# A change to a kernel

A Trainium2 kernel in raw Bass. Each change is traced through the code before it is run; then its result is given, and at the end why.

## The inputs

From the reference program:

~~~python
D_MODEL = 1024
BATCH = 1
SEQ = 512
DEPTH = 2
N_MEM = 256
N_HEADS = 4
HEAD_DIM = 64
BRANCH_W = N_HEADS * HEAD_DIM
N_BRANCH = 5
ROPE_THETA = 500000.0
ROT_64 = 16
ROT_32 = 8
Q_BLOCK = 128
IDX_HEADS = 8
IDX_DIM = 32
TOPK_MAX = 256
MOBA_BLOCK = 256
MOBA_TOPK = 3
MOBA_Q_CHUNK = 64
DIFF_DIM = 32
Q_LORA = 256
KV_LORA = 128
MLA_NOPE = 64
MLA_ROPE = 32
MLA_V = 64
DN_ALPHA = (2 * DEPTH) ** 0.25
DN_BETA = (8 * DEPTH) ** -0.25
LN_EPS = 1e-5
RMS_EPS = 1e-6
IN_LAYOUT = (
    ("a_q", BRANCH_W), ("a_k", BRANCH_W), ("a_v", BRANCH_W),
    ("i_q", IDX_HEADS * IDX_DIM), ("i_k", IDX_DIM), ("i_w", IDX_HEADS),
    ("b_q", BRANCH_W), ("b_k", BRANCH_W), ("b_v", BRANCH_W),
    ("c_q", BRANCH_W), ("c_k", BRANCH_W), ("c_v", BRANCH_W),
    ("d_cq", Q_LORA), ("d_ckv", KV_LORA), ("d_kr", MLA_ROPE),
    ("e_q", BRANCH_W),
    ("z", N_BRANCH * BRANCH_W),
    ("g", N_BRANCH * D_MODEL),
)
IN_WIDTH = sum(s for _, s in IN_LAYOUT)
def setup_inputs(seed: int = 0) -> dict:
    key = jax.random.key(seed)
    ks = jax.random.split(key, 16)
    f32 = jnp.float32
    def nrm(k, shape, scale):
        return jax.random.normal(k, shape, f32) * scale
    return {
        "x": nrm(ks[0], (BATCH, SEQ, D_MODEL), 1.0),
        "mem": nrm(ks[1], (BATCH, N_MEM, D_MODEL), 1.0),
        "ln0_g": 1.0 + nrm(ks[2], (D_MODEL,), 0.02),
        "ln0_b": nrm(ks[3], (D_MODEL,), 0.02),
        "w_in": nrm(ks[4], (DEPTH, D_MODEL, IN_WIDTH), D_MODEL ** -0.5),
        "mla_q_norm": 1.0 + nrm(ks[5], (DEPTH, Q_LORA), 0.02),
        "w_uq": nrm(ks[6], (DEPTH, Q_LORA, N_HEADS * (MLA_NOPE + MLA_ROPE)), Q_LORA ** -0.5),
        "mla_kv_norm": 1.0 + nrm(ks[7], (DEPTH, KV_LORA), 0.02),
        "w_ukv": nrm(ks[8], (DEPTH, KV_LORA, N_HEADS * (MLA_NOPE + MLA_V)), KV_LORA ** -0.5),
        "diff_lam": nrm(ks[9], (DEPTH, 4, DIFF_DIM), 0.1),
        "diff_norm": 1.0 + nrm(ks[10], (DEPTH, 2 * DIFF_DIM), 0.02),
        "w_mem_kv": nrm(ks[11], (DEPTH, D_MODEL, 2 * BRANCH_W), D_MODEL ** -0.5),
        "w_branch": nrm(ks[12], (DEPTH, N_BRANCH, BRANCH_W, D_MODEL), BRANCH_W ** -0.5 * DN_BETA),
        "w_out": nrm(ks[13], (DEPTH, D_MODEL, D_MODEL), D_MODEL ** -0.5 * DN_BETA),
        "ln_g": 1.0 + nrm(ks[14], (DEPTH, D_MODEL), 0.02),
        "ln_b": nrm(ks[15], (DEPTH, D_MODEL), 0.02),
    }
def setup_inputs(seed=0):
    import zlib
    import numpy as np
    out = dict(_drawn_inputs(seed))
    spreads = {}
    factors = {'mem': 7.104,
     'ln0_g': 2.775,
     'ln0_b': 2.668,
     'mla_q_norm': 8.0,
     'w_uq': 5.112,
     'mla_kv_norm': 8.0,
     'w_ukv': 3.924,
     'diff_lam': 8.0,
     'diff_norm': 8.0,
     'w_mem_kv': 6.735}
    for name, (base, spread) in spreads.items():
        noise = np.random.default_rng([zlib.crc32(name.encode()), seed]).standard_normal(out[name].shape)
        drawn = base * np.exp(spread * noise) if base else spread * noise
        out[name] = __import__('jax').numpy.asarray(drawn.astype(out[name].dtype))
    for name, factor in factors.items():
        out[name] = (out[name] * factor).astype(out[name].dtype)
    return out
~~~

## The kernel

This version passes the check below. Parts that the changes do not touch are left out, as marked.

~~~python
from contextlib import ExitStack
import numpy as np
import concourse.bass as bass
from concourse import mybir
F32 = mybir.dt.float32
F32R = mybir.dt.float32r
ALU = mybir.AluOpType
ACT = mybir.ActivationFunctionType
AX = mybir.AxisListType
P = 128
D = 1024
T = 512
DEPTH = 2
NT = T // P
KD = D // P
MEM = 256
NH = 4
HD = 64
BW = NH * HD
N_BRANCH = 5
IH, ID = 8, 32
TOPK = min(256, T // 4)
ROUNDS = TOPK // 8
QL, KVL = 256, 128
MR = 32
# ... lines 26 to 41 left out
SCALE = {"A": HD ** -0.5, "B": HD ** -0.5, "C": (HD // 2) ** -0.5, "D": (HD + MR) ** -0.5, "E": HD ** -0.5}
# ... lines 43 to 51 left out
for _b in "ABCDE":
    for _c in range(2):
        CHUNKS[f"g{_b}{_c}"] = [(OFF["g"] + BRANCH[_b] * D + _c * 512, 512)]
WIDTH = {c: sum(w for _, w in r) for c, r in CHUNKS.items()}
WIDTH["O0"] = WIDTH["O1"] = 512
ORDER = ["IX", "E", "A1", "A0", "gE0", "gE1", "B1", "B0", "gA0", "gA1", "C0", "C1", "D0", "D1",
         "gB0", "gB1", "gC0", "gC1", "gD0", "gD1", "O0", "O1"]
LAG_T, LAG_V = 2, 3
# ... lines 60 to 70 stand in the diff
    groups = [(c, kh, t, part) for c in ORDER for kh in range(2) for t in range(NT) for part in range(2)]
    at = {g: i for i, g in enumerate(groups)}
    extra = [[] for _ in groups]
    def spread(steps, first, last):
        a, b = at[first + (0,)], at[last + (1,)]
        for i, s in enumerate(steps):
            extra[a + (i * (b - a + 1)) // len(steps)].extend(s)
    halves = [(c, kh) for c in ORDER for kh in range(2)]
    for i in range(1, len(halves)):
        c, kh = halves[i - 1]
        extra[at[(c, kh, 0, 0)]].append(("split",) + halves[i])
        if c[0] == "g" and kh == 0:
            extra[at[(c, 0, 1, 0)]].append(("splitb", c))
    start = [("mkv",), ("split", ORDER[0], 0), ("xj", 0, 0), ("xj", 0, 1), ("xj", 1, 0), ("xj", 1, 1)]
    extra[at[(ORDER[0], 0, 0, 1)]] += [("xj", 2, 0), ("xj", 2, 1)]
# ... lines 86 to 110 stand in the diff
    spread(att_steps("D"), ("gC0", 0, 1), ("gC1", 1, 3))
    spread(tiles("yj", "D"), ("gD0", 0, 0), ("gD0", 0, 3))
    spread([[("mj", t, 0), ("mj", t, 1)] for t in range(2)], ("gD1", 1, 2), ("gD1", 1, 3))
    extra[at[("O0", 0, 0, 1)]] += [("mj", 2, 0), ("mj", 2, 1)]
    extra[at[("O0", 0, 1, 1)]] += [("mj", 3, 0), ("mj", 3, 1)]
    extra[at[("O1", 1, 1, 1)]] += [("l1", 0)]
    extra[at[("O1", 1, 2, 1)]] += [("l1", 1), ("l2", 0)]
    extra[at[("O1", 1, 3, 1)]] += [("l1", 2), ("l2", 1), ("l1", 3), ("l2", 2), ("l2", 3)]
    steps = list(start)
    for g, more in zip(groups, extra):
        steps.append(("grp",) + g)
        steps += more
    return steps
# ... lines 124 to 130 stand in the diff
        if c[0] == "g":
# ... lines 132 to 138 stand in the diff
assert len(LOADS) % NRAW == 0 and len(SPLITS) % NW == 0
C_MASK, C_ID = 0, T
C_ROPE = C_ID + P
R64, R32, RM = 0, 32, 48
ROPE_W = 48 + 2 * MR
C_LAM = C_ROPE + NT * ROPE_W
C_EPS = C_LAM + 2 * DEPTH
C_RE = C_EPS + 2
C_N = C_RE + 1
# ... lines 148 to 170 left out
        self.sem, self.n, self.base, self.known = sem, 0, 0, known
    def step(self, key, by=1):
        self.n += by
        self.known.setdefault(key, self.n - self.base if key[0] != "first" else self.n)
        return by
# ... lines 176 to 181 left out
    def at(self, layer, key):
        if key[0] == "first":
            return self.known.get(key, 1)
        return self.known.get("ahead", 0) + layer * self.known.get("per_layer", 0) + self.known.get(key, 1)
def build(nc, known, x, mem, ln0_g, ln0_b, w_in, mla_q_norm, w_uq, mla_kv_norm, w_ukv, diff_lam,
          diff_norm, w_mem_kv, w_branch, w_out, ln_g, ln_b, consts, out):
    with ExitStack() as ctx:
        def sb(name, shape, dt=F32):
            return ctx.enter_context(nc.sbuf_tensor(name, shape, dt))
        def tally(name):
            return Tally(ctx.enter_context(nc.semaphore(name)), known.setdefault(name, {}))
        X = sb("residual", [P, NT, D])
        XTH = sb("stationary_head", [P, KD, T], F32R)
        XTL = sb("stationary_rest", [P, KD, T], F32R)
        RAW = sb("raw_weights", [P, NRAW, 4 * 512])
# ... lines 197 to 200 left out
        ST = sb("staged_features", [P, NT, 512])
        VZ = sb("values_and_gates", [P, 2, NT, 512])
        KC = sb("mla_keys", [P, 2, NH, HD + MR])
        QK = sb("queries_keys_T", [P, 4, T])
        QK2 = sb("queries_keys_T2", [P, 4, T])
        M = sb("merged", [P, NT, D])
# ... lines 207 to 211 left out
        SC_W = [0, 0, 2 * P, 5 * P]
        SC = sb("index_scores", [P, 9 * P])
        IW = sb("index_weights", [P, NT, IH])
        LN_IN = VZ[:, 0, :, :].rearrange("p t n -> p (t n)")
# ... lines 216 to 219 left out
        PRM_N = QL + KVL + HD + 4 * ID
        PRM = sb("layer_norms", [P, PRM_N])
        CN = sb("consts_sb", [P, C_N])
        JNK = KC[:].rearrange("p a h c -> p (a h c)")[:, 0:QL]
        DS = sb("vector_scratch", [P, 512])
        DF = sb("diff_out", [P, BW])
        NMX = sb("max_of_scores", [P, 4])
        RS = sb("row_sums", [P, 2, 8])
        RI = sb("reciprocals", [P, 8])
        SS = sb("norm_sums", [P, 16])
        BN = sb("norm_stats", [P, 16])
        LAM = sb("lambdas", [P, 8])
        DN = sb("diff_norm_scaled", [P, HD])
        TOP = sb("top_eight", [P, 8])
        G = [ctx.enter_context(nc.psum_tensor(f"product{i}", [P, 512], F32)) for i in range(NT)]
        U = ctx.enter_context(nc.psum_tensor("branch_product", [P, 512], F32))
        S = ctx.enter_context(nc.psum_tensor("scores", [P, 512], F32))
# ... lines 237 to 243 stand in the diff
        ln_in = tally("first_norm_loaded")
        stored = tally("stored")
        gemm = tally("product_done")
        u_done = tally("branch_product_done")
        s_done = tally("scores_done")
        t_done = tally("transposes_done")
        v_done = tally("context_done")
        m_done = tally("small_products_done")
        head = tally("head_split")
        act_out = tally("activated_ready")
        copied = tally("product_copied")
        exped = tally("probabilities_ready")
        moved = tally("transposed_moved")
        rooted = tally("root_ready")
# ... lines 258 to 261 left out
        gated = tally("gates_ready")
        roped = tally("rotated")
        final = tally("branch_tile_ready")
        rest = tally("rest_of_stationary")
        summed = tally("squares_summed")
        residual = tally("residual_added")
        v_chain = tally("vector_step")
# ... lines 269 to 275 stand in the diff
            for c in mine:
                c.layer(layer)
        ident = CN[:, C_ID:C_ID + P]
        def mask(w):
            return CN[:, C_MASK + T - w:C_MASK + T]
        def rope(t, off, half):
            at = C_ROPE + t * ROPE_W + off
            return CN[:, at:at + 2 * half], CN[:, at + 2 * half:at + 3 * half], CN[:, at + 3 * half:at + 4 * half]
        def raw_slot(item):
            return LOADS.index(item) % NRAW
# ... lines 286 to 290 left out
        def unit(b, u):
            per = 8 if b == "C" else 4
            t, j = u // per, u % per
            return t, j, MEM if b == "E" else (t + 1) * P
# ... lines 295 to 297 left out
            same = [s for s in PLAN if s[0] == key_step[0]]
            i = same.index(key_step)
            return same[i - 1] if i else None
        block = ctx.enter_context(nc.Block())
        @block.sync
# ... lines 303 to 315 stand in the diff
                        old, Lo = LOADS[i - NRAW], L
                    elif L > 0:
                        old, Lo = LOADS[len(LOADS) - NRAW + i], L - 1
                    else:
                        old, Lo = None, 0
                    if old is None:
                        pass
                    elif old[0] == "mk":
# ... lines 324 to 341 stand in the diff
                                     w_mem_kv[L, item[1] * 512:(item[1] + 1) * 512, :].rearrange("(k p) n -> p k n", p=P)).then_inc(sem.sem, sem.step(item, 16))
                    elif item[0] == "wb":
                        b, c = BRANCH[item[1][1]], int(item[1][2])
                        sp.dma_start(RAW[:, s, 0:1024].rearrange("p (k n) -> p k n", k=2),
                                     w_branch[L, b, :, c * 512:(c + 1) * 512].rearrange("(k p) n -> p k n", p=P)).then_inc(sem.sem, sem.step(item, 16))
                    elif item[0] == "du":
# ... lines 348 to 356 stand in the diff
                                     w_out[L, kh * 512:(kh + 1) * 512, c * 512:(c + 1) * 512].rearrange("(k p) n -> p k n", p=P)).then_inc(sem.sem, sem.step(item, 16))
                    else:
                        c, kh = item
                        view = half_view(RAW, s, c)
                        at, ranges = 0, CHUNKS[c]
                        for j, (c0, w) in enumerate(ranges):
                            key = item if j == len(ranges) - 1 else ("part", c, kh)
                            sp.dma_start(view[:, :, at:at + w],
                                         w_in[L, kh * 512:(kh + 1) * 512, c0:c0 + w].rearrange("(k p) n -> p k n", p=P)).then_inc(sem.sem, sem.step(key, 16))
                            at += w
            for t in range(NT):
                sp.wait_ge(normed.sem, normed.at(DEPTH - 1, ("t", t)))
                sp.dma_start(out[0, t * P:(t + 1) * P, :], X[:, t, :]).then_inc(stored.sem, stored.step(("first", t), 16))
            sp.wait_ge(stored.sem, stored.at(0, ("first", NT - 1)))
        @block.gpsimd
        def _(pool):
            def offset(L, t, key, b):
                pool.wait_ge(gained.sem, gained.at(L, key))
                nc.gpsimd.tensor_tensor(X[:, t, :], X[:, t, :], b, ALU.add).then_inc(normed.sem, normed.step(key))
# ... lines 376 to 385 stand in the diff
                        sw, sr, n = w_slot(*item), raw_slot(item), 4 * WIDTH[item[0]]
                        nc.gpsimd.tensor_tensor(WL[:, sw, 0:n], RAW[:, sr, 0:n], WH[:, sw, 0:n].bitcast(F32),
                                                ALU.subtract).then_inc(lo_done.sem, lo_done.step(item))
                    elif step[0] == "splitb":
                        item = ("wb", step[1])
                        pool.wait_ge(head.sem, head.at(L, item))
                        sr = raw_slot(item)
                        nc.gpsimd.tensor_tensor(WBL[:].rearrange("p k n -> p (k n)"), RAW[:, sr, 0:1024],
                                                WBH[:].rearrange("p k n -> p (k n)").bitcast(F32),
                                                ALU.subtract).then_inc(lo_done.sem, lo_done.step(item))
        @block.tensor
        def _(pe):
            freed = {}
            def claim(bank):
                if bank in freed:
                    c, L, key = freed.pop(bank)
# ... lines 402 to 406 left out
            pe.wait_ge(first_in.sem, first_in.at(0, ("first", "c")))
            pe.wait_ge(mem_in.sem, mem_in.at(0, ("first", "m")))
# ... lines 409 to 412 left out
                last.then_inc(t_done.sem, t_done.step(("first", "mem", j)))
                freed[f"G{j}"] = (moved, 0, ("first", j))
            for L in range(DEPTH):
                new_layer([gemm, u_done, s_done, t_done, v_done, m_done], L)
                for step in PLAN:
                    kind = step[0]
                    if kind == "grp":
                        _, c, kh, t, part = step
# ... lines 421 to 458 left out
                    elif kind == "mkv":
# ... lines 460 to 463 left out
                                pe.wait_ge(moved.sem, moved.at(0, ("first", j)))
                        for kh in range(2):
                            rw = raw[raw_slot(("mk", kh))]
                            pe.wait_ge(rw.sem, rw.at(L, ("mk", kh)))
# ... lines 468 to 479 left out
                    elif kind in ("xj", "mj"):
                        _, t, j = step
# ... lines 482 to 485 left out
                                pe.wait_ge(normed.sem, normed.at(0, ("first", t)))
# ... lines 487 to 490 left out
                            pe.wait_ge(used.sem, used.at(L, ("gD1", t)))
# ... lines 492 to 509 left out
                            pe.wait_ge(copied.sem, copied.at(L, ("E", t)))
                            src, n, w = VZ[:, 1, t, :], 2, P
                        elif kind == "ixj":
                            pe.wait_ge(roped.sem, roped.at(L, ("IX", t)))
# ... lines 514 to 518 left out
                            pe.wait_ge(gated.sem, gated.at(L, ("D0", t)))
# ... lines 520 to 533 left out
                    elif kind == "du":
# ... lines 535 to 537 left out
                        if t == 0:
                            rw = raw[raw_slot(("du", 0))]
                            pe.wait_ge(rw.sem, rw.at(L, ("du", 0)))
                        pe.wait_ge(moved.sem, moved.at(L, ("cj", t)))
# ... lines 542 to 549 left out
                    elif kind == "I":
                        _, t, h = step
                        claim("U")
                        if h == 0:
                            pe.wait_ge(moved.sem, moved.at(L, ("ixj", t)))
# ... lines 555 to 558 left out
                    elif kind == "S":
                        _, b, u = step
# ... lines 561 to 582 left out
                    elif kind == "T":
                        _, b, u = step
# ... lines 585 to 591 left out
                    elif kind == "V":
                        _, b, u = step
# ... lines 594 to 610 left out
        def _(act):
            th_n = [0]
            th_users = []
            def th_slot(L, key):
                n = th_n[0]
                if n >= 2:
                    Lo, ko = th_users[n - 2]
# ... lines 618 to 621 left out
            def copy(dst, src, scale=1.0):
                return nc.scalar.activation(dst, src, ACT.Copy, scale=scale)
            def chain(ins):
                ins.then_inc(a_chain.sem, a_chain.step(("n",)))
                act.wait_ge(a_chain.sem, a_chain.n)
            def normalize(L, t, key):
# ... lines 628 to 633 stand in the diff
                nc.scalar.activation(SS[:, 12 + t:13 + t], BN[:, 4 * t + 1:4 * t + 2], ACT.Sqrt,
                                     bias=CN[:, C_EPS:C_EPS + 1]).then_inc(rooted.sem, rooted.step(("first", t)))
                normalize(0, t, ("first", t))
            for j in range(4):
                act.wait_ge(t_done.sem, t_done.at(0, ("first", "mem", j)))
                copy(MEMT[:, 2 * j:2 * j + 2, :], G[j][:].rearrange("p (k n) -> p k n", k=2)).then_inc(moved.sem, moved.step(("first", j)))
            for L in range(DEPTH):
                new_layer([head, act_out, copied, exped, moved, rooted, scaled, a_chain], L)
                for step in PLAN:
                    kind = step[0]
                    if kind == "split":
                        item = step[1:]
                        rw = raw[raw_slot(item)]
# ... lines 647 to 654 left out
                    elif kind == "splitb":
                        item = ("wb", step[1])
                        rw = raw[raw_slot(item)]
# ... lines 658 to 662 left out
                            act.wait_ge(u_done.sem, u_done.at(L - 1, ("gD1", NT - 1)))
# ... lines 664 to 672 left out
                    elif kind in ("xj", "mj"):
                        _, t, j = step
# ... lines 675 to 677 left out
                    elif kind == "yj":
                        _, b, t = step
# ... lines 680 to 708 left out
                    elif kind == "I":
                        _, t, h = step
# ... lines 711 to 714 left out
                    elif kind == "S":
                        _, b, u = step
                        t, j, w = unit(b, u)
                        act.wait_ge(masked.sem, masked.at(L, (b, u)))
                        nc.scalar.activation(SM[:, u % 2, 0:w], SM[:, u % 2, 0:w], ACT.Exp, bias=NMX[:, u % 2:u % 2 + 1],
                                             scale=SCALE[b], accum_out=RS[:, t % 2, j:j + 1]).then_inc(exped.sem, exped.step((b, u)))
                    elif kind == "T":
                        _, b, u = step
# ... lines 723 to 735 stand in the diff
                            continue
                        if c in ("A0", "B0", "C0"):
                            act.wait_ge(gemm.sem, gemm.at(L, (c, 1, t)))
                            copy(ST[:, t, :], G[t][:]).then_inc(copied.sem, copied.step((c, t)))
                        elif c == "IX":
                            act.wait_ge(gemm.sem, gemm.at(L, (c, 1, t)))
                            copy(IW[:, t, :], G[t][:, 288:296], scale=(IH * ID) ** -0.5).then_inc(copied.sem, copied.step(("iw", t)))
                            copy(ST[:, t, 0:288], G[t][:, 0:288]).then_inc(copied.sem, copied.step((c, t)))
                        elif c in ("E", "A1", "B1", "C1", "D1"):
                            s = th_slot(L, (c, t))
                            act.wait_ge(gemm.sem, gemm.at(L, (c, 1, t)))
                            z0 = 0 if c == "D1" else BW
                            nc.scalar.activation(TH[:, s, 0:BW], G[t][:, z0:z0 + BW], ACT.Tanh, scale=0.5).then_inc(act_out.sem, act_out.step((c, t)))
                            if c != "D1":
                                copy(VZ[:, vz(c[0]), t, 0:BW], G[t][:, 0:BW]).then_inc(copied.sem, copied.step((c, t)))
                        elif c == "D0":
                            if t == 0:
                                act.wait_ge(summed.sem, summed.at(L, ("lam",)))
                                nc.scalar.activation(LAM[:, 2:4], LAM[:, 0:2], ACT.Exp).then_inc(rooted.sem, rooted.step(("lam",)))
                            act.wait_ge(gemm.sem, gemm.at(L, (c, 1, t)))
                            copy(ST[:, t, 384:416], G[t][:, 384:416]).then_inc(copied.sem, copied.step((c, t)))
                            chain(nc.scalar.activation(JNK, G[t][:, 0:QL], ACT.Square, accum_out=SS[:, 8:9]))
                            chain(nc.scalar.activation(JNK[:, 0:KVL], G[t][:, QL:QL + KVL], ACT.Square, accum_out=SS[:, 9:10]))
                            if t > 0:
                                act.wait_ge(gated.sem, gated.at(L, ("D0", t - 1)))
                            nc.scalar.activation(SS[:, 10:11], SS[:, 8:9], ACT.Sqrt, scale=1.0 / QL,
                                                 bias=CN[:, C_RE:C_RE + 1]).then_inc(rooted.sem, rooted.step(("cq", t)))
                            nc.scalar.activation(SS[:, 11:12], SS[:, 9:10], ACT.Sqrt, scale=1.0 / KVL,
                                                 bias=CN[:, C_RE:C_RE + 1]).then_inc(rooted.sem, rooted.step(("D0", t)))
                        elif c[0] == "g":
                            s = th_slot(L, (c, t))
                            act.wait_ge(gemm.sem, gemm.at(L, (c, 1, t)))
                            nc.scalar.activation(TH[:, s, :], G[t][:], ACT.Tanh, scale=0.5).then_inc(act_out.sem, act_out.step((c, t)))
                        elif c == "O1":
                            act.wait_ge(summed.sem, summed.at(L, ("ln", t)))
                            nc.scalar.activation(SS[:, 12 + t:13 + t], BN[:, 4 * t + 1:4 * t + 2], ACT.Sqrt,
                                                 bias=CN[:, C_EPS + 1:C_EPS + 2]).then_inc(rooted.sem, rooted.step(("ln", t)))
        @block.vector
        def _(dve):
            th_n = [0]
            latest = []
            def note(tally, key):
                latest[:] = [tally, tally.n + 1]
                return tally.step(key)
# ... lines 780 to 782 left out
            def chain(ins):
                ins.then_inc(v_chain.sem, v_chain.step(("n",)))
                dve.wait_ge(v_chain.sem, v_chain.n)
            def rotate(xv, heads, half, t, off, ticks):
                cc, sn, sp_ = rope(t, off, half)
                r = DS[:, 0:heads * 2 * half].rearrange("p (h r) -> p h r", h=heads)
                chain(nc.vector.tensor_tensor(r[:, :, 0:half], xv[:, :, half:2 * half],
                                              sn.unsqueeze(1).to_broadcast([P, heads, half]), ALU.mult))
                chain(nc.vector.tensor_tensor(r[:, :, half:2 * half], xv[:, :, 0:half],
                                              sp_.unsqueeze(1).to_broadcast([P, heads, half]), ALU.mult))
                chain(nc.vector.tensor_tensor(xv[:, :, 0:2 * half], xv[:, :, 0:2 * half],
                                              cc.unsqueeze(1).to_broadcast([P, heads, 2 * half]), ALU.mult))
                ins = nc.vector.tensor_tensor(xv[:, :, 0:2 * half], xv[:, :, 0:2 * half], r, ALU.add)
                if ticks is None:
                    chain(ins)
                else:
                    ins.then_inc(roped.sem, note(roped, ticks))
# ... lines 800 to 803 left out
            def scale(L, t, root_key, key):
# ... lines 805 to 808 left out
                                               op1=ALU.mult).then_inc(summed.sem, note(summed, key + ("scale",)))
            def gain(L, t, key, g):
                dve.wait_ge(scaled.sem, scaled.at(L, key))
                nc.vector.tensor_tensor(X[:, t, :], X[:, t, :], g, ALU.mult).then_inc(gained.sem, note(gained, key))
            dve.wait_ge(first_in.sem, first_in.at(0, ("first", "c")))
            for t in range(NT):
                dve.wait_ge(x_in[t].sem, x_in[t].at(0, ("first", t)))
                settle()
                stats(t, ("first", t))
                scale(0, t, ("first", t), ("first", t))
                if t > 0:
                    gain(0, t - 1, ("first", t - 1), LN_IN[:, 0:D])
                else:
                    dve.wait_ge(ln_in.sem, ln_in.at(0, ("first", 1)))
            gain(0, NT - 1, ("first", NT - 1), LN_IN[:, 0:D])
            for L in range(DEPTH):
                new_layer([masked, used, gated, roped, final, rest, summed, residual, gained, v_chain], L)
# ... lines 826 to 835 stand in the diff
                        bank = TP if j == 0 else O
                        q = slice(t * P, (t + 1) * P)
                        nc.vector.tensor_tensor(XTL[:, 4 * j:4 * j + 4, q], bank[:].rearrange("p (k n) -> p k n", k=4),
                                                XTH[:, 4 * j:4 * j + 4, q].bitcast(F32), ALU.subtract).then_inc(rest.sem, note(rest, (kind[0], t, j)))
                    elif kind == "yj":
                        _, b, t = step
# ... lines 842 to 851 left out
                    elif kind == "I":
                        _, t, h = step
# ... lines 854 to 866 left out
                    elif kind == "K":
                        _, t, r = step
# ... lines 869 to 873 left out
                    elif kind == "S":
                        _, b, u = step
                        t, j, w = unit(b, u)
                        dve.wait_ge(s_done.sem, s_done.at(L, step))
                        if b == "A" and t > 0:
                            bias = SC[:, SC_W[t]:SC_W[t] + w]
                        elif b == "E":
                            bias = CN[:, C_MASK:C_MASK + w]
                        else:
                            bias = mask(w)
# ... lines 884 to 887 left out
                    elif kind == "V":
                        _, b, u = step
# ... lines 890 to 900 left out
                        if b == "C" and j == 7:
# ... lines 902 to 905 left out
                            nc.vector.tensor_tensor(DS[:].rearrange("p (h c) -> p h c", h=8),
                                                    O[:].rearrange("p (h c) -> p h c", h=8),
                                                    RI[:].unsqueeze(2).to_broadcast([P, 8, HD]), ALU.mult).then_inc(summed.sem, note(summed, ("C", t)))
                            dve.wait_ge(summed.sem, summed.at(L, ("C", t)))
                            ds = DS[:].rearrange("p (h c d) -> p h c d", h=NH, c=2)
                            df = DF[:].rearrange("p (h c) -> p h c", h=NH)
                            chain(nc.vector.tensor_tensor(df, ds[:, :, 0, :], ds[:, :, 1, :], ALU.add))
# ... lines 913 to 923 stand in the diff
                            continue
                        if c in ("A0", "B0"):
                            dve.wait_ge(copied.sem, copied.at(L, (c, t)))
                            rotate(ST[:, t, :].rearrange("p (h c) -> p h c", h=8), 8, 8, t, R64, (c, t))
                        elif c == "C0":
# ... lines 929 to 935 left out
                        elif c in ("E", "A1", "B1", "C1", "D1"):
                            s = th_n[0] % 2
                            th_n[0] += 1
                            z0 = 0 if c == "D1" else BW
                            dve.wait_ge(act_out.sem, act_out.at(L, (c, t)))
                            if c != "D1":
                                dve.wait_ge(copied.sem, copied.at(L, (c, t)))
                            nc.vector.scalar_tensor_tensor(out=VZ[:, vz(c[0]), t, BW:2 * BW], in0=TH[:, s, 0:BW], scalar=1.0,
                                                           in1=G[t][:, z0:z0 + BW], op0=ALU.add,
# ... lines 945 to 951 stand in the diff
                                nc.vector.tensor_reduce(LAM[:, 0:2], DS[:, 0:2 * ID].rearrange("p (a d) -> p a d", a=2), AX.X,
                                                        ALU.add).then_inc(summed.sem, note(summed, ("lam",)))
                                dve.wait_ge(rooted.sem, rooted.at(L, ("lam",)))
                                chain(nc.vector.tensor_tensor(LAM[:, 5:6], LAM[:, 3:4], LAM[:, 2:3], ALU.subtract))
# ... lines 956 to 969 stand in the diff
                            cc = int(c[2])
                            m = M[:, t, cc * 512:(cc + 1) * 512]
                            dve.wait_ge(act_out.sem, act_out.at(L, (c, t)))
                            dve.wait_ge(u_done.sem, u_done.at(L, (c, t)))
                            if c[1] == "E":
                                nc.vector.scalar_tensor_tensor(out=m, in0=TH[:, s, :], scalar=1.0, in1=U[:], op0=ALU.add,
                                                               op1=ALU.mult).then_inc(used.sem, note(used, (c, t)))
                            else:
                                chain(nc.vector.scalar_tensor_tensor(out=TH[:, s, :], in0=TH[:, s, :], scalar=1.0, in1=U[:],
                                                                     op0=ALU.add, op1=ALU.mult))
                                nc.vector.tensor_tensor(m, m, TH[:, s, :], ALU.add).then_inc(used.sem, note(used, (c, t)))
                        elif c[0] == "O":
                            cc = int(c[1])
                            xc = X[:, t, cc * 512:(cc + 1) * 512]
                            dve.wait_ge(gemm.sem, gemm.at(L, (c, 1, t)))
                            nc.vector.scalar_tensor_tensor(out=xc, in0=G[t][:], scalar=0.5 / ALPHA, in1=xc, op0=ALU.mult,
                                                           op1=ALU.add).then_inc(residual.sem, note(residual, (c, t)))
# ... lines 987 to 994 stand in the diff
def kernel(**inputs):
    import numpy as _np
    import concourse.bacc as _bacc
    from concourse import mybir as _mybir
    from concourse.bass_utils import run_bass_kernel_spmd as _run
# ... lines 1000 to 1002 left out
    for _ in range(2):
        nc = _bacc.Bacc("TRN2", target_bir_lowering=False, num_devices=1)
        args = [nc.dram_tensor(name, a.shape, _mybir.dt.from_np(a.dtype), kind="ExternalInput").ap()
                for name, a in arrays.items()]
        args.append(nc.dram_tensor("out_0_dram", (1, T, D), _mybir.dt.float32, kind="ExternalOutput").ap())
# ... lines 1008 to 1010 left out
~~~

## The check

Each version is built for the chip and then run in the instruction-level simulator with its race detector on. The run must end, and the outputs must be finite and agree with the reference within bounds. A version can fail by a data race, a semaphore race, a deadlock, NaN or inf, wrong values, a read of memory that it has not written, or a refusal by the build. The simulator fills memory that was never written with NaN and refuses most reads of bytes that still belong to an earlier tile.

## Change 1, to the kernel above

~~~diff
--- before.py
+++ after.py
@@ -60,11 +60,16 @@
 def att_steps(b):
     n = UNITS[b]
     out = []
-    for i in range(n + LAG_V):
+    for i in range(n + LAG_V + (3 if b == "C" else 0)):
         first = [("S", b, i)] if i < n else []
         if 0 <= i - LAG_V < n:
             first.insert(0, ("V", b, i - LAG_V))
         second = [("T", b, i - LAG_T)] if 0 <= i - LAG_T < n else []
+        if b == "C":
+            for lag, kind in ((1, "R"), (3, "F")):
+                t, j = divmod(i - LAG_V - lag, 8)
+                if j == 7 and 0 <= t < NT:
+                    second.append((kind, t))
         out += [[x for x in first if x[0] == "V"] + second, [x for x in first if x[0] == "S"]]
     return out
 def plan():
@@ -86,25 +91,26 @@
     extra[at[(ORDER[0], 0, 1, 1)]] += [("xj", 3, 0), ("xj", 3, 1)]
     def tiles(*kind):
         return [[kind + (t,)] for t in range(NT)]
-    spread(tiles("ixj"), ("IX", 1, 1), ("E", 0, 0))
+    spread(tiles("ixj"), ("IX", 1, 3), ("E", 0, 1))
     idx = [[("I", t, h)] for t in range(1, NT) for h in range(IH)]
-    spread(idx, ("E", 0, 1), ("A1", 1, 3))
+    spread(idx, ("E", 0, 2), ("A1", 1, 3))
     rounds = [[("K", t, r)] for t in range(1, NT) for r in range(ROUNDS)] + [[("KB",)]]
     spread(rounds[:ROUNDS], ("E", 1, 3), ("A1", 0, 3))
     spread(rounds[ROUNDS:2 * ROUNDS], ("A1", 1, 0), ("A0", 1, 0))
     spread(rounds[2 * ROUNDS:], ("A0", 1, 1), ("B1", 0, 1))
-    spread(tiles("ej"), ("E", 1, 1), ("A1", 0, 0))
+    spread(tiles("ej"), ("E", 1, 2), ("A1", 0, 0))
     spread(att_steps("E"), ("A1", 0, 1), ("A0", 1, 3))
-    spread(tiles("qk", "A"), ("A0", 1, 1), ("gE0", 0, 0))
-    spread(tiles("yj", "E"), ("gE0", 0, 1), ("gE0", 1, 0))
+    spread(tiles("qk", "A"), ("A0", 1, 2), ("gE0", 0, 1))
+    spread(tiles("yj", "E"), ("gE0", 0, 1), ("gE0", 0, 3))
     spread(att_steps("A"), ("B1", 0, 1), ("B0", 1, 0))
-    spread(tiles("qk", "B"), ("B0", 1, 1), ("gA0", 0, 0))
+    spread(tiles("qk", "B"), ("B0", 1, 2), ("gA0", 0, 1))
     spread(tiles("yj", "A"), ("gA0", 0, 0), ("gA0", 0, 3))
-    spread(att_steps("B"), ("gA0", 0, 1), ("gA1", 1, 3))
+    spread(att_steps("B"), ("gA0", 0, 2), ("gA1", 1, 3))
     spread(tiles("yj", "B"), ("C0", 0, 0), ("C0", 0, 3))
-    spread(tiles("qk", "C"), ("C0", 1, 1), ("C1", 0, 0))
+    spread(tiles("qk", "C"), ("C0", 1, 2), ("C1", 0, 1))
     spread(att_steps("C"), ("C1", 1, 1), ("gB1", 0, 3))
-    spread(tiles("cj"), ("D1", 0, 0), ("D1", 1, 1))
+    spread([[("rms", t)] for t in range(NT)], ("D0", 1, 1), ("D1", 0, 0))
+    spread(tiles("cj"), ("D1", 0, 1), ("gB0", 0, 0))
     spread([[("du", 0), ("du", 1)], [("dj", 0), ("du", 2)], [("dj", 1), ("du", 3)], [("dj", 2)], [("dj", 3)]],
            ("gB1", 1, 0), ("gC0", 0, 0))
     spread(tiles("yj", "C"), ("gC0", 0, 0), ("gC0", 0, 3))
@@ -124,7 +130,7 @@
 PLAN = plan()
 SPLITS = [(c, kh) for c in ORDER for kh in range(2)]
 def loads():
-    out = [("mk", 0), ("mk", 1)]
+    out = [("mk", 0), ("mk", 1), ("prm", 0)]
     for c in ORDER:
         out.append((c, 0))
         out.append((c, 1))
@@ -132,7 +138,6 @@
             out.append(("wb", c))
         if c == "gB1":
             out.append(("du", 0))
-    out.append(("ln", 0))
     return out
 LOADS = loads()
 NRAW, NW = 2, 2
@@ -237,7 +242,6 @@
         TP = ctx.enter_context(nc.psum_tensor("transposed", [P, 512], F32))
         O = ctx.enter_context(nc.psum_tensor("context", [P, 512], F32))
         raw = [tally(f"raw_loaded{i}") for i in range(NRAW)]
-        prm_in = tally("norms_loaded")
         first_in = tally("consts_loaded")
         x_in = [tally(f"x_loaded{t}") for t in range(NT)]
         mem_in = tally("memory_loaded")
@@ -269,7 +273,8 @@
         gained = tally("gain_applied")
         lo_done = tally("rest_split")
         normed = tally("normed")
-        every = [*raw, prm_in, first_in, *x_in, mem_in, ln_in, stored, gemm, u_done, s_done, t_done, v_done, m_done, head,
+        prm_copied = tally("norms_copied")
+        every = [*raw, prm_copied, first_in, *x_in, mem_in, ln_in, stored, gemm, u_done, s_done, t_done, v_done, m_done, head,
                  act_out, copied, exped, moved, rooted, a_chain, masked, used, gated, roped, final, rest,
                  summed, residual, normed, scaled, gained, v_chain, lo_done]
         def new_layer(mine, layer):
@@ -303,13 +308,8 @@
         def _(sp):
             sp.dma_start(CN[:], consts).then_inc(first_in.sem, first_in.step(("first", "c"), 16))
             sp.dma_start(MEM_IN, mem[0].rearrange("(t p) d -> p t d", p=P)).then_inc(mem_in.sem, mem_in.step(("first", "m"), 16))
-            for t in range(NT):
-                sp.dma_start(X[:, t, :], x[0, t * P:(t + 1) * P, :]).then_inc(x_in[t].sem, x_in[t].step(("first", t), 16))
-                if t == 0:
-                    sp.dma_start(LN_IN[:, 0:D], ln0_g.partition_broadcast(P)).then_inc(ln_in.sem, ln_in.step(("first", 0), 16))
-                    sp.dma_start(LN_IN[:, D:2 * D], ln0_b.partition_broadcast(P)).then_inc(ln_in.sem, ln_in.step(("first", 1), 16))
             for L in range(DEPTH):
-                new_layer([*raw, prm_in], L)
+                new_layer([*raw, ln_in], L)
                 for i, item in enumerate(LOADS):
                     s = i % NRAW
                     if i >= NRAW:
@@ -324,18 +324,14 @@
                         sp.wait_ge(m_done.sem, m_done.at(Lo, ("mkv", old[1])))
                     elif old[0] == "du":
                         sp.wait_ge(m_done.sem, m_done.at(Lo, ("du", NT - 1)))
-                    elif old[0] == "ln":
-                        sp.wait_ge(normed.sem, normed.at(Lo, ("t", NT - 1)))
+                    elif old[0] == "prm":
+                        sp.wait_ge(prm_copied.sem, prm_copied.at(Lo, ("prm",)))
                     else:
                         sp.wait_ge(lo_done.sem, lo_done.at(Lo, old))
-                    if i == 4:
-                        if L > 0:
-                            sp.wait_ge(final.sem, final.at(L - 1, ("D", NT - 1)))
-                        at = 0
-                        for src, w in ((mla_q_norm[L], QL), (mla_kv_norm[L], KVL), (diff_norm[L], HD),
-                                       (diff_lam[L].rearrange("a b -> (a b)"), 4 * ID)):
-                            sp.dma_start(PRM[:, at:at + w], src.partition_broadcast(P)).then_inc(prm_in.sem, prm_in.step(("n", at), 16))
-                            at += w
+                    if item == ("gD1", 0):
+                        sp.wait_ge(t_done.sem, t_done.at(L, ("yj", "C", NT - 1)))
+                        sp.dma_start(LN_IN[:, 0:D], ln_g[L].partition_broadcast(P)).then_inc(ln_in.sem, ln_in.step(("half",), 16))
+                        sp.dma_start(LN_IN[:, D:2 * D], ln_b[L].partition_broadcast(P)).then_inc(ln_in.sem, ln_in.step(("ln",), 16))
                     sem = raw[s]
                     if item[0] == "mk":
                         sp.dma_start(RAW[:, s, :].rearrange("p (k n) -> p k n", k=4),
@@ -348,9 +344,13 @@
                         sp.dma_start(RAW[:, s, 0:768].rearrange("p (k n) -> p k n", k=2),
                                      w_uq[L].rearrange("(k p) n -> p k n", p=P)).then_inc(sem.sem, sem.step(("half", "du"), 16))
                         sp.dma_start(RAW[:, s, 768:1280], w_ukv[L]).then_inc(sem.sem, sem.step(item, 16))
-                    elif item[0] == "ln":
-                        sp.dma_start(RAW[:, s, 0:D], ln_g[L].partition_broadcast(P)).then_inc(sem.sem, sem.step(("half", "ln"), 16))
-                        sp.dma_start(RAW[:, s, D:2 * D], ln_b[L].partition_broadcast(P)).then_inc(sem.sem, sem.step(item, 16))
+                    elif item[0] == "prm":
+                        at = 0
+                        for src, w in ((mla_q_norm[L], QL), (mla_kv_norm[L], KVL), (diff_norm[L], HD),
+                                       (diff_lam[L].rearrange("a b -> (a b)"), 4 * ID)):
+                            key = item if at + w == PRM_N else ("part", "prm", at)
+                            sp.dma_start(RAW[:, s, at:at + w], src.partition_broadcast(P)).then_inc(sem.sem, sem.step(key, 16))
+                            at += w
                     elif item[0][0] == "O":
                         c, kh = int(item[0][1]), item[1]
                         sp.dma_start(RAW[:, s, :].rearrange("p (k n) -> p k n", k=4),
@@ -376,10 +376,15 @@
             for t in range(NT):
                 offset(0, t, ("first", t), LN_IN[:, D:2 * D])
             for L in range(DEPTH):
-                new_layer([lo_done, normed], L)
+                new_layer([lo_done, normed, prm_copied], L)
+                if L > 0:
+                    pool.wait_ge(final.sem, final.at(L - 1, ("D", NT - 1)))
+                rw = raw[raw_slot(("prm", 0))]
+                pool.wait_ge(rw.sem, rw.at(L, ("prm", 0)))
+                nc.gpsimd.tensor_copy(PRM[:], RAW[:, raw_slot(("prm", 0)), 0:PRM_N]).then_inc(prm_copied.sem, prm_copied.step(("prm",)))
                 for step in PLAN:
                     if step[0] == "l2":
-                        offset(L, step[1], ("t", step[1]), RAW[:, raw_slot(("ln", 0)), D:2 * D])
+                        offset(L, step[1], ("t", step[1]), LN_IN[:, D:2 * D])
                     if step[0] == "split":
                         item = step[1:]
                         pool.wait_ge(head.sem, head.at(L, item))
@@ -628,6 +633,11 @@
                 act.wait_ge(summed.sem, summed.at(L, key + ("scale",)))
                 nc.scalar.activation(X[:, t, :], X[:, t, :], ACT.Identity, bias=BN[:, 4 * t + 3:4 * t + 4],
                                      scale=BN[:, 4 * t + 2:4 * t + 3]).then_inc(scaled.sem, scaled.step(key))
+            for t in range(NT):
+                act.dma_start(X[:, t, :], x[0, t * P:(t + 1) * P, :]).then_inc(x_in[t].sem, x_in[t].step(("first", t), 16))
+                if t == 0:
+                    act.dma_start(LN_IN[:, 0:D], ln0_g.partition_broadcast(P)).then_inc(ln_in.sem, ln_in.step(("first", 0), 16))
+                    act.dma_start(LN_IN[:, D:2 * D], ln0_b.partition_broadcast(P)).then_inc(ln_in.sem, ln_in.step(("first", 1), 16))
             act.wait_ge(first_in.sem, first_in.at(0, ("first", "c")))
             for t in range(NT):
                 act.wait_ge(summed.sem, summed.at(0, ("first", t)))
@@ -723,13 +733,11 @@
                         t, j, w = unit(b, u)
                         act.wait_ge(t_done.sem, t_done.at(L, step))
                         copy(PT[:, 0:w], TP[:, 0:w]).then_inc(moved.sem, moved.step(step))
-                    elif kind == "V":
-                        _, b, u = step
-                        t, j, w = unit(b, u)
-                        if b == "C" and j == 7:
-                            act.wait_ge(summed.sem, summed.at(L, ("Cn", t)))
-                            nc.scalar.activation(SS[:, 4:8], SS[:, 0:4], ACT.Sqrt, scale=1.0 / HD,
-                                                 bias=CN[:, C_RE:C_RE + 1]).then_inc(rooted.sem, rooted.step(("C", t)))
+                    elif kind == "R":
+                        t = step[1]
+                        act.wait_ge(summed.sem, summed.at(L, ("Cn", t)))
+                        nc.scalar.activation(SS[:, 4:8], SS[:, 0:4], ACT.Sqrt, scale=1.0 / HD,
+                                             bias=CN[:, C_RE:C_RE + 1]).then_inc(rooted.sem, rooted.step(("C", t)))
                     elif kind == "grp":
                         _, c, kh, t, part = step
                         if kh == 0 or part == 0:
@@ -826,10 +834,20 @@
                 for step in PLAN:
                     kind = step[0]
                     settle()
-                    if kind == "l1":
+                    if kind == "rms":
+                        t = step[1]
+                        dve.wait_ge(rooted.sem, rooted.at(L, ("D0", t)))
+                        chain(nc.vector.reciprocal(RI[:, 0:2], SS[:, 10:12]))
+                        chain(nc.vector.scalar_tensor_tensor(out=ST[:, t, 0:QL], in0=G[t][:, 0:QL], scalar=RI[:, 0:1],
+                                                     in1=PRM[:, 0:QL], op0=ALU.mult, op1=ALU.mult))
+                        rotate(ST[:, t, 384:416].rearrange("p (h c) -> p h c", h=1), 1, MR // 2, t, RM, ("kr", t))
+                        dve.wait_ge(roped.sem, roped.at(L, ("kr", t)))
+                        nc.vector.scalar_tensor_tensor(out=ST[:, t, QL:QL + KVL], in0=G[t][:, QL:QL + KVL], scalar=RI[:, 1:2],
+                                                   in1=PRM[:, QL:QL + KVL], op0=ALU.mult, op1=ALU.mult).then_inc(gated.sem, note(gated, ("D0", t)))
+                    elif kind == "l1":
                         scale(L, step[1], ("ln", step[1]), ("t", step[1]))
                     elif kind == "l2":
-                        gain(L, step[1], ("t", step[1]), RAW[:, raw_slot(("ln", 0)), 0:D])
+                        gain(L, step[1], ("t", step[1]), LN_IN[:, 0:D])
                     elif kind in ("xj", "mj"):
                         _, t, j = step
                         dve.wait_ge(moved.sem, moved.at(L, step))
@@ -913,11 +931,14 @@
                             chain(nc.vector.tensor_tensor(DS[:, 0:BW], DF[:], DF[:], ALU.mult))
                             nc.vector.tensor_reduce(SS[:, 0:4], DS[:, 0:BW].rearrange("p (h c) -> p h c", h=NH), AX.X,
                                                     ALU.add).then_inc(summed.sem, note(summed, ("Cn", t)))
-                            dve.wait_ge(rooted.sem, rooted.at(L, ("C", t)))
-                            chain(nc.vector.reciprocal(RI[:, 0:4], SS[:, 4:8]))
-                            chain(nc.vector.tensor_tensor(df, df, RI[:, 0:4].unsqueeze(2).to_broadcast([P, NH, HD]), ALU.mult))
-                            chain(nc.vector.tensor_tensor(df, df, DN[:].unsqueeze(1).to_broadcast([P, NH, HD]), ALU.mult))
-                            nc.vector.tensor_tensor(z, z, DF[:], ALU.mult).then_inc(final.sem, note(final, (b, t)))
+                    elif kind == "F":
+                        t = step[1]
+                        z, df = VZ[:, 0, t, BW:2 * BW], DF[:].rearrange("p (h c) -> p h c", h=NH)
+                        dve.wait_ge(rooted.sem, rooted.at(L, ("C", t)))
+                        chain(nc.vector.reciprocal(RI[:, 0:4], SS[:, 4:8]))
+                        chain(nc.vector.tensor_tensor(df, df, RI[:, 0:4].unsqueeze(2).to_broadcast([P, NH, HD]), ALU.mult))
+                        chain(nc.vector.tensor_tensor(df, df, DN[:].unsqueeze(1).to_broadcast([P, NH, HD]), ALU.mult))
+                        nc.vector.tensor_tensor(z, z, DF[:], ALU.mult).then_inc(final.sem, note(final, ("C", t)))
                     elif kind == "grp":
                         _, c, kh, t, part = step
                         if kh == 0 or part == 0:
@@ -945,7 +966,7 @@
                                                            op1=ALU.mult).then_inc(used.sem, note(used, (c, t)))
                         elif c == "D0":
                             if t == 0:
-                                dve.wait_ge(prm_in.sem, prm_in.at(L, ("n", QL + KVL + HD)))
+                                dve.wait_ge(prm_copied.sem, prm_copied.at(L, ("prm",)))
                                 dl = PRM[:, QL + KVL + HD:].rearrange("p (a b d) -> p a b d", a=2, b=2)
                                 chain(nc.vector.tensor_tensor(DS[:, 0:2 * ID].rearrange("p (a d) -> p a d", a=2),
                                                               dl[:, :, 0, :], dl[:, :, 1, :], ALU.mult))
@@ -956,14 +977,6 @@
                                 chain(nc.vector.tensor_tensor(LAM[:, 4:5], LAM[:, 5:6], CN[:, C_LAM + L:C_LAM + L + 1], ALU.add))
                                 chain(nc.vector.tensor_scalar(DN[:], PRM[:, QL + KVL:QL + KVL + HD],
                                                               CN[:, C_LAM + DEPTH + L:C_LAM + DEPTH + L + 1], None, ALU.mult))
-                            dve.wait_ge(rooted.sem, rooted.at(L, ("D0", t)))
-                            chain(nc.vector.reciprocal(RI[:, 0:2], SS[:, 10:12]))
-                            chain(nc.vector.scalar_tensor_tensor(out=ST[:, t, 0:QL], in0=G[t][:, 0:QL], scalar=RI[:, 0:1],
-                                                                 in1=PRM[:, 0:QL], op0=ALU.mult, op1=ALU.mult))
-                            rotate(ST[:, t, 384:416].rearrange("p (h c) -> p h c", h=1), 1, MR // 2, t, RM, ("kr", t))
-                            dve.wait_ge(roped.sem, roped.at(L, ("kr", t)))
-                            nc.vector.scalar_tensor_tensor(out=ST[:, t, QL:QL + KVL], in0=G[t][:, QL:QL + KVL], scalar=RI[:, 1:2],
-                                                           in1=PRM[:, QL:QL + KVL], op0=ALU.mult, op1=ALU.mult).then_inc(gated.sem, note(gated, (c, t)))
                         elif c[0] == "g":
                             s = th_n[0] % 2
                             th_n[0] += 1
@@ -987,8 +1000,7 @@
                             if cc == 1:
                                 dve.wait_ge(residual.sem, residual.at(L, (c, t)))
                                 if t == 0:
-                                    rw = raw[raw_slot(("ln", 0))]
-                                    dve.wait_ge(rw.sem, rw.at(L, ("ln", 0)))
+                                    dve.wait_ge(ln_in.sem, ln_in.at(L, ("ln",)))
                                 stats(t, ("ln", t))
 _INS = ["x", "mem", "ln0_g", "ln0_b", "w_in", "mla_q_norm", "w_uq", "mla_kv_norm", "w_ukv", "diff_lam",
         "diff_norm", "w_mem_kv", "w_branch", "w_out", "ln_g", "ln_b"]
~~~

### Trace

1. Hunks in the diff's order.
 - `att_steps`: for C, three more trips and new steps `("R", t)` and `("F", t)`.
 - `plan`: later starts for `ixj`, `idx`, `ej`, `qk` and B attention; `yj E` ends earlier; new `("rms", t)` steps; `cj` moved.
 - `loads`: `("prm", 0)` enters at index 2 and `("ln", 0)` leaves the end.
 - Tallies: `prm_in` goes, `prm_copied` comes.
 - Sync queue: the X and first-norm loads leave; `ln_in` joins `new_layer`; `LN_IN` is reloaded before `("gD1", 0)`; `prm` goes through RAW.
 - Pool: `tensor_copy` RAW to PRM; `l2` reads `LN_IN`.
 - Scalar: issues the X and `ln0` loads; `V` becomes `R`.
 - Vector: `rms`, `F`, `l2`, and waits on `prm_copied` and `ln_in`.

2. RAW slots. One load is added and one removed, so the count and its parity stay. In layer 0, mk0 takes slot 0, mk1 slot 1, prm slot 0 (after `m_done` of mkv 0), (IX,0) slot 1 and (IX,1) slot 0. The last waits `prm_copied.at(Lo, ("prm",))`. In layer 1, slots 0 and 1 wait for `lo_done` of the two O1 halves. The pool's subtraction follows `head`, so both readers of those bytes are finished. This closes.

3. The four prm DMAs share a semaphore. Can the pool's wait pass early? The widths are 256, 128, 64 and 128, summing to `PRM_N` = 576, so the last gets `key = item` and the wait needs all 64 increments. The next load in the slot comes only after the copy. The Trainium skill's DMA page warns that two in-flight DMAs can fill an intermediate count; this wait is for the full count. Both copy operands are SBUF, legal for GpSimd.

4. Can the pool's copy block the start? It stands after the layer 0 `offset` calls and before any split. It needs prm, which needs mkv 0 on TensorE. The printed mkv lines wait on `moved` and on the raw loads, not on `lo_done`. No cycle shows. In layer 1 the pool waits for `final` of (D, 3) of layer 0, work already earlier in the plan. This closes.

5. `rms` placement. From (D0,1,1,0) to (D1,0,0,1) are 8 groups; four steps land at offsets 0, 2, 4, 6, after (D0,1,1,0), (D0,1,2,0), (D0,1,3,0) and (D1,0,0,0). Scalar's D0 work for t=1 sits in group (D0,1,1,1) and waits `gated.at(L, ("D0", 0))`; vector reaches rms 0 one group earlier, and it needs only `rooted` (D0, 0). The same holds for t=2 and t=3. No cycle between these queues.

6. `R` and `F`. For t=0, V of j=7 is at i=10, R at i=11, F at i=13; for t=3 they are i=34, 35 and 37, and the loop runs to i=37. The next V with j=7 is eight trips on, so DF is consumed first. Is DN written before F of t=0? The range has 62 groups and the list 76 entries; F is entry 26, at offset 21, (D0,1,3,1). DN is written in group (D0,1,0,1), offset 15. `rms` and `F` each write RI and use it inside the same step with chained waits. The SS columns 10:12 and 4:8 are disjoint. This closes on the printed lines.

7. `LN_IN` reload. It is `VZ[:, 0, :, :]`. The sync queue waits for `t_done` of `("yj", "C", NT - 1)` first, the last transposes of plane 0 if C is its last user; the `vz` lines are left out. Nothing printed shows a clash.

8. The counts of `ln_in`. This tally formerly had one issuing block; now two blocks step it: sync for `("half",)` and `("ln",)`, scalar for `("first", 0)` and `("first", 1)`. Which number does `("first", 1)` receive?
 `step` does `self.n += by`, then `self.known.setdefault(key, self.n - self.base if key[0] != "first" else self.n)`. A first key records the absolute Python running count, in tracing order rather than in chip order.
 The blocks stand in the order sync, gpsimd, tensor, scalar, vector. Tracing sync first gives n = 16 and 32 in layer 0, then 48 and 64 in layer 1. Scalar's steps then bring n to 80 for `("first", 0)` and 96 for `("first", 1)`. The second build uses these recorded values.

9. Could `layer` mend this? Its body is left out. `at` for a first key returns `self.known.get(key, 1)` with no offset added, and `step` stores `self.n` whole. Scalar's first steps stand before its own `new_layer`, whose list does not contain `ln_in`. Nothing printed lowers n between sync's last step and scalar's first. The value stays 96.

10. Follow vector on the chip. After `scale(0, 0, ...)` at t=0 the else branch runs `dve.wait_ge(ln_in.sem, ln_in.at(0, ("first", 1)))`, a wait for 96. Scalar's two DMAs raise the semaphore to 32. The other 64 come from sync: 32 in layer 0 and 32 in layer 1, each before the load of `("gD1", 0)`.
 Sync's first pair waits for `t_done` of `("yj", "C", 3)`. That needs layer 0 attention on TensorE, which needs `xj`, whose printed wait is `normed.at(0, ("first", t))`. `normed` comes from pool's `offset`, which waits `gained`. `gained` comes from vector's `gain`, behind the wait for 96. The semaphore stays at 32, and the ring is vector, pool, tensor, sync, vector.

11. The layer waits are wrong by the same cause. At layer 0 the sync block meets n = 0, so the offset ahead of the layers would be 0 and `("ln",)` would mean 32, a value that the first norm loads alone reach. Vector would pass it without the reload. That wait lies at O1, far behind the block in step 10, so it is not reached.

12. Does an earlier race come before the stall? The X loads on scalar's queue have one tally each, and vector waits each before `stats`. The `ln0` loads write `LN_IN` before any value work. The place of `MEM_IN` is left out. No printed earlier access is unordered.

13. Weighing. The wait for 96 is certain on every schedule if the blocks are traced as written, and it blocks the first gain. The premature `("ln",)` wait ranks second. The remaining doubt is the order in which the builder runs the block bodies: with scalar traced before sync, the counts would come out right. The forecast is a hang in the opening normalization.

Verdict before the run: it deadlocks (chance of passing: 12 in 100).

### Result

The version deadlocked.

~~~text
DeadlockException: Deadlock detected!
simulate(): machine quiescent with 29 timeline(s) still parked — deadlock:
  core 0 I-10843: parked on SemWait { wait: SyncWait { sync_type: semaphore, id: 108, ant_name: Some("first_norm_loaded"), wait_mode: sem_ge_imm, wait_value: Some(96), wait_reg: None }, receive_overhead_ns: 11 }
  core 0 I-326: parked on SemWait { wait: SyncWait { sync_type: semaphore, id: 133, ant_name: Some("gain_applied"), wait_mode: sem_ge_imm, wait_value: Some(1), wait_reg: None }, receive_overhead_ns: 35 }
  core 0 I-57: parked on SemWait { wait: SyncWait { sync_type: semaphore, id: 115, ant_name: Some("small_products_done"), wait_mode: sem_ge_imm, wait_value: Some(1), wait_reg: None }, receive_overhead_ns: 0 }
[cut]
~~~

## Trying a fix

Step 8 found it, with step 11 its second half: `first_norm_loaded` parks at `Some(96)`, sync's 64 plus scalar's 32; step 10's ring explains `gain_applied` at 1. The list is cut. Sync's reloads need their own tally, which also makes `("ln",)` await the reload.

~~~diff
--- before.py
+++ after.py
@@ -247,4 +247,5 @@
         mem_in = tally("memory_loaded")
         ln_in = tally("first_norm_loaded")
+        layer_ln = tally("layer_norm_loaded")
         stored = tally("stored")
         gemm = tally("product_done")
@@ -275,5 +276,5 @@
         normed = tally("normed")
         prm_copied = tally("norms_copied")
-        every = [*raw, prm_copied, first_in, *x_in, mem_in, ln_in, stored, gemm, u_done, s_done, t_done, v_done, m_done, head,
+        every = [*raw, prm_copied, first_in, *x_in, mem_in, ln_in, layer_ln, stored, gemm, u_done, s_done, t_done, v_done, m_done, head,
                  act_out, copied, exped, moved, rooted, a_chain, masked, used, gated, roped, final, rest,
                  summed, residual, normed, scaled, gained, v_chain, lo_done]
@@ -310,5 +311,5 @@
             sp.dma_start(MEM_IN, mem[0].rearrange("(t p) d -> p t d", p=P)).then_inc(mem_in.sem, mem_in.step(("first", "m"), 16))
             for L in range(DEPTH):
-                new_layer([*raw, ln_in], L)
+                new_layer([*raw, layer_ln], L)
                 for i, item in enumerate(LOADS):
                     s = i % NRAW
@@ -331,6 +332,6 @@
                     if item == ("gD1", 0):
                         sp.wait_ge(t_done.sem, t_done.at(L, ("yj", "C", NT - 1)))
-                        sp.dma_start(LN_IN[:, 0:D], ln_g[L].partition_broadcast(P)).then_inc(ln_in.sem, ln_in.step(("half",), 16))
-                        sp.dma_start(LN_IN[:, D:2 * D], ln_b[L].partition_broadcast(P)).then_inc(ln_in.sem, ln_in.step(("ln",), 16))
+                        sp.dma_start(LN_IN[:, 0:D], ln_g[L].partition_broadcast(P)).then_inc(layer_ln.sem, layer_ln.step(("half",), 16))
+                        sp.dma_start(LN_IN[:, D:2 * D], ln_b[L].partition_broadcast(P)).then_inc(layer_ln.sem, layer_ln.step(("ln",), 16))
                     sem = raw[s]
                     if item[0] == "mk":
@@ -1001,5 +1002,5 @@
                                 dve.wait_ge(residual.sem, residual.at(L, (c, t)))
                                 if t == 0:
-                                    dve.wait_ge(ln_in.sem, ln_in.at(L, ("ln",)))
+                                    dve.wait_ge(layer_ln.sem, layer_ln.at(L, ("ln",)))
                                 stats(t, ("ln", t))
 _INS = ["x", "mem", "ln0_g", "ln0_b", "w_in", "mla_q_norm", "w_uq", "mla_kv_norm", "w_ukv", "diff_lam",
~~~

`ln_in` is now stepped by scalar alone, so `("first", 1)` records 32. `layer_ln` starts at 0, and `("ln",)` should mean 32 in layer 0 and 64 in layer 1, each counting both reload DMAs. It costs one more semaphore. The stall hid everything after the first norm: the plane of `VZ` under `LN_IN`, the moved attention steps and `rms` may still clash through left-out lines. The printed order favours a pass. Chance of passing: 80 in 100.

The patched version failed with a data race.

~~~text
RaceCondition: Single-core race (core 0)
WRITE(norm_sums) without proper synchronization with prior op READ(norm_sums) which is Activation instruction #307, but this WRITE is only synchronized with Activation instructions through #306.
Prior Instruction I-9316 : ACT Activation wait:S[scalar_step]>=2 out=[dt.float32@norm_sums_set+10:[[16, 128], [1, 1]]] in=[dt.float32@norm_sums_set+8:[[16, 128], [1, 1]], dt.float32@consts_sb_set+1094:[[1095, 128], [1, 1]], 0.00390625, 0] func=ActivationFunctionType.Sqrt  update:S[root_ready]++1
Current Instruction I-9324 : ACT Activation out=[dt.float32@mla_keys_set:[[768, 128], [1, 256]], dt.float32@norm_sums_set+8:[[16, 128], [1, 1]]] in=[dt.float32@product1_set:[[512, 128], [1, 256]], 0, 1, 0] func=ActivationFunctionType.Square  update:S[scalar_step]++1
~~~

### A second try, on top of the first

The first fault is gone: the run reaches layer work, and a second fault that it hid shows. The prior instruction's `Sqrt` (`root_ready`, out `+10`) reads `norm_sums` column 8; the current `Square` on `product1` overwrites it for t=1. Its order reaches only #306, not #307. Before the change, vector waited for `rooted` of `("D0", 0)` inside group (D0,1,0,1), then masked a C score on which scalar's `Exp` waited. Now the lines moved into `rms` run after group (D0,1,1,0), behind that group's attention step, so nothing returns the order before (D0,1,1,1). Scalar's `gated` wait stands only before its own `Sqrt`. A repair that keeps these columns must order the `Square` write of column 8 after the earlier tile's `Sqrt` read of it. Moving that wait above both `Square` instructions does so for every t and adds no count.

~~~diff
--- before.py
+++ after.py
@@ -764,8 +764,8 @@
                             act.wait_ge(gemm.sem, gemm.at(L, (c, 1, t)))
                             copy(ST[:, t, 384:416], G[t][:, 384:416]).then_inc(copied.sem, copied.step((c, t)))
+                            if t > 0:
+                                act.wait_ge(gated.sem, gated.at(L, ("D0", t - 1)))
                             chain(nc.scalar.activation(JNK, G[t][:, 0:QL], ACT.Square, accum_out=SS[:, 8:9]))
                             chain(nc.scalar.activation(JNK[:, 0:KVL], G[t][:, QL:QL + KVL], ACT.Square, accum_out=SS[:, 9:10]))
-                            if t > 0:
-                                act.wait_ge(gated.sem, gated.at(L, ("D0", t - 1)))
                             nc.scalar.activation(SS[:, 10:11], SS[:, 8:9], ACT.Sqrt, scale=1.0 / QL,
                                                  bias=CN[:, C_RE:C_RE + 1]).then_inc(rooted.sem, rooted.step(("cq", t)))
~~~

`gated` of `("D0", t - 1)` follows vector's wait for `rooted` of `("D0", t - 1)`, which comes after both earlier `Sqrt` reads, so columns 8 to 11 are all free. No cycle arises: `rms` for t-1 needs nothing of the two `Square` instructions behind the wait. No semaphore count changes. `R` and `F` keep their own order through `Cn` and `rooted`. What remains is a later clash through left-out lines, such as `cj`, or in layer 1. Chance of passing: 80 in 100.

The patched version passed the check.

The run confirms the two patches together; neither the full repair nor the moved wait alone was run on a chip or proven apart. The separate tally cures the stall. The moved `gated` wait closes the race with more order than needed: a wait on `rooted` of `("D0", t - 1)` would cover both reads. It gives up any overlap of the `Square` instructions with `rms` of t-1. The first try's sentence that the printed order favours a pass was wrong: the second fault shows in the printed D0 and `rms` lines.

## Why change 1 failed

The rule for the first fault comes from `step` and is confirmed by the first message: a `"first"` key records the tracing-order count, so the wait also counts what earlier-traced blocks add to that tally, and those increments must be able to arrive before the wait has to pass. Before change 1 only sync stepped `ln_in`, and the value was 32. A chip would be harmed too: a semaphore wait that cannot be satisfied hangs it, as the Trainium skill's page on debugging hangs describes (not run).

The rule for the second comes from the second message: program order on scalar's queue does not satisfy the check, so a write over bytes that an earlier compute instruction of that engine reads needs a wait or an explicit drain that covers the read. Vector's `rooted` wait inside the D0 group used to supply it through the score steps between two tiles. The run does not show whether a chip would give wrong values here.

The trace in hindsight. The forecast was right on the deadlock. Steps 8 and 10 decided it: sync's 64 counts are traced ahead of scalar's 32, and only scalar's 32 can arrive before the wait for 96.

Step 10 is incomplete. It closes the ring through `xj` and sync's `t_done` wait, both real, but the printed wait for `small_products_done` 1 shows a stop already at the memory products, likely with sync held before `prm`. Their `MEMT` copies stand behind scalar's remaining normalizations, which need vector.

The result settles the doubts of steps 9 and 13: `layer` did not lower the count, and sync was traced before scalar. Step 11's early `("ln",)` wait rests on the left-out body of `layer` and was not run; the patched version lacks it, since only the reloads step `layer_ln`.

The second fault lay in a gap of steps 5 and 6. Step 5 looked for cycles only, and step 6 compared columns 10:12 and 4:8 of SS but not column 8, whose order had hung on the place of the moved vector lines. Steps 7 and 12 leaned on left-out lines; the patched version's pass shows no clash there.

To carry over. When a load moves to another engine's block while its semaphore counter gains steps in an earlier-traced block, recompute every recorded wait value in tracing order and compare it with the increments that can arrive before that wait. When a wait moves to a later step, list every buffer whose reuse it ordered, those of the other engine included.
